# A change to a kernel

A Trainium2 kernel in raw Bass. Each change is traced through the code before it is run; then its result is given, and at the end why.

## The inputs

From the reference program:

~~~python
D_MODEL = 1024
BATCH = 1
SEQ = 1024
DEPTH = 2
DEC_BATCH = 8
DEC_SEQ = 4
PAST_LEN = 256
PAGE_SIZE = 128
N_A_LAYERS = DEPTH // 2
N_B_LAYERS = DEPTH - N_A_LAYERS
N_HEADS = 16
HEAD_DIM = D_MODEL // N_HEADS
CONV_WIDTH = 31
D_FF = 256 * math.ceil(8 * D_MODEL / (3 * 256))
Q_BLOCK = 128
LOGIT_BIAS_INIT = -6.0
RMS_EPS = 1e-6
LN_EPS = 1e-5
kernel_name = 'yoco_conformer_conv_stick_breaking_step'
_drawn_inputs = setup_inputs
def setup_inputs(seed: int = 0) -> dict:
    key = jax.random.key(seed)
    ks = jax.random.split(key, 32)
    f32 = jnp.float32
    n_pages = PAST_LEN // PAGE_SIZE
    n_used = DEC_BATCH * n_pages
    n_phys = n_used + max(1, n_used // 4)
    hd = N_HEADS * HEAD_DIM
    def nrm(k, shape, scale=1.0):
        return jax.random.normal(k, shape, f32) * scale
    page_table = jax.random.permutation(ks[5], n_phys)[:n_used].reshape(DEC_BATCH, n_pages).astype(jnp.int32)
    return {
        'x_prompt': nrm(ks[0], (BATCH, SEQ, D_MODEL)),
        'x_sample': nrm(ks[1], (DEC_BATCH, DEC_SEQ, D_MODEL)),
        'state_conv': nrm(ks[2], (N_A_LAYERS, DEC_BATCH, CONV_WIDTH - 1, D_MODEL), 0.5),
        'cache_k': nrm(ks[3], (n_phys, PAGE_SIZE, N_HEADS, HEAD_DIM)),
        'cache_v': nrm(ks[4], (n_phys, PAGE_SIZE, N_HEADS, HEAD_DIM)),
        'page_table': page_table,
        'norm_mix': 1.0 + nrm(ks[6], (DEPTH, D_MODEL), 0.02),
        'norm_ffn': 1.0 + nrm(ks[7], (DEPTH, D_MODEL), 0.02),
        'conv_w_pw1': nrm(ks[8], (N_A_LAYERS, D_MODEL, 2 * D_MODEL), D_MODEL ** -0.5),
        'conv_b_pw1': nrm(ks[9], (N_A_LAYERS, 2 * D_MODEL), 0.02),
        'conv_w_dw': nrm(ks[10], (N_A_LAYERS, CONV_WIDTH, D_MODEL), CONV_WIDTH ** -0.5),
        'conv_b_dw': nrm(ks[11], (N_A_LAYERS, D_MODEL), 0.02),
        'conv_ln_g': 1.0 + nrm(ks[12], (N_A_LAYERS, D_MODEL), 0.02),
        'conv_ln_b': nrm(ks[13], (N_A_LAYERS, D_MODEL), 0.02),
        'conv_w_pw2': nrm(ks[14], (N_A_LAYERS, D_MODEL, D_MODEL), D_MODEL ** -0.5),
        'conv_b_pw2': nrm(ks[15], (N_A_LAYERS, D_MODEL), 0.02),
        'kv_norm': 1.0 + nrm(ks[16], (D_MODEL,), 0.02),
        'w_kv': nrm(ks[17], (D_MODEL, 2 * hd), D_MODEL ** -0.5),
        'w_q': nrm(ks[18], (N_B_LAYERS, D_MODEL, hd), 0.5 * D_MODEL ** -0.5),
        'w_o': nrm(ks[19], (N_B_LAYERS, hd, D_MODEL), hd ** -0.5),
        'b_logit': LOGIT_BIAS_INIT + nrm(ks[24], (N_B_LAYERS, N_HEADS), 0.5),
        'ffn_w_gate': nrm(ks[20], (DEPTH, D_MODEL, D_FF), D_MODEL ** -0.5),
        'ffn_w_up': nrm(ks[21], (DEPTH, D_MODEL, D_FF), D_MODEL ** -0.5),
        'ffn_w_down': nrm(ks[22], (DEPTH, D_FF, D_MODEL), D_FF ** -0.5),
        'final_norm': 1.0 + nrm(ks[23], (D_MODEL,), 0.02),
    }
def setup_inputs(seed=0):
    import zlib
    import numpy as np
    out = dict(_drawn_inputs(seed))
    spreads = {}
    factors = {'cache_k': 3.433,
     'norm_ffn': 3.001,
     'conv_ln_g': 3.802,
     'conv_ln_b': 4.125,
     'kv_norm': 8.21,
     'w_q': 2.948,
     'final_norm': 8.446,
     'conv_b_pw2': 4.222}
    for name, (base, spread) in spreads.items():
        noise = np.random.default_rng([zlib.crc32(name.encode()), seed]).standard_normal(out[name].shape)
        drawn = base * np.exp(spread * noise) if base else spread * noise
        out[name] = __import__('jax').numpy.asarray(drawn.astype(out[name].dtype))
    for name, factor in factors.items():
        out[name] = (out[name] * factor).astype(out[name].dtype)
    return out
~~~

## The kernel

This version passes the check below. Parts that the changes do not touch are left out, as marked.

~~~python
from contextlib import ExitStack
import numpy as np
import concourse.bass as bass
from concourse import mybir
F32 = mybir.dt.float32
F32R = mybir.dt.float32r
I32 = mybir.dt.int32
ALU = mybir.AluOpType
ACT = mybir.ActivationFunctionType
ds = bass.ds
P = 128
D = 1024
KC = D // P
SEQ = 1024
NB, NQ = 8, 4
NS = NB * NQ
T = SEQ + NS
NTG = 3
TG = T // NTG
PT2 = SEQ - 2 * TG
FC = 2816 // P
NG = FC // 2
# ... lines 23 to 28 stand in the diff
QT = 512
CLIP = 30.0
LN_EXP_SET = 6
PARAMS = [("g_mix0", 8), ("g_ffn0", 8), ("g_kv", 8), ("g_mix1", 8), ("g_ffn1", 8), ("g_final", 8),
          ("b_pw1", 16), ("b_dw", 8), ("ln_g", 8), ("ln_b", 8), ("b_pw2", 8), ("w_dw", 8 * W)]
NPAR = sum(n for _, n in PARAMS)
# ... lines 35 to 37 left out
U_K = U_FFN0 + 3 * FC
# ... lines 39 to 42 left out
UNITS = U_FFN1 + 3 * FC
# ... lines 44 to 46 left out
def attention_steps():
    steps = []
    for e in range(2):
        for qt in range(SEQ // QT):
            top = (qt + 1) * (QT // P) - 1
            for b in range(top, -1, -1):
                c0 = max(0, P * (b - qt * (QT // P)))
                steps.append(dict(e=e, qt=qt, b=b, c0=c0, diag=b >= qt * (QT // P), first=b == top, last=b == 0,
                                  carry0=min(QT, c0 + P) if b >= qt * (QT // P) else 0))
    masks = carries = 0
    for s in steps:
        masks += s["diag"]
        carries += 0 if s["last"] else (1 if s["first"] or not s["diag"] else 2)
# ... lines 60 to 65 left out
def wait_alone(eng, semaphore, value):
    eng.wait_ge(semaphore, value)
    eng.sem_inc(PASSED[0], 1)
PASSED = [None]
def build(nc, x_t, params, wstream, conv_state, cache_kt, cache_v, page_table, bias_row, bias_dec,
          y_t, u_tail, us_tail, k_t, v_nat, q_scr):
    ctx = ExitStack()
    def sem(name):
        return ctx.enter_context(nc.semaphore(name))
# ... lines 75 to 83 left out
    par = sb("par", [P, NPAR])
    eps = sb("eps", [P, 2])
    mean_w = sb("mean_w", [P, P])
    ident = sb("ident", [P, P])
# ... lines 88 to 90 left out
    ssq = sb("ssq", [P, T])
    sq = sb("sq", [P, 2, TG])
    lnv = sb("lnv", [P, TG])
    xg = sb("xg", [P, 3, TG])
    q_dec = sb("q_dec", [P, KC, NB, 2 * NQ])
    with ExitStack() as r:
        cv = sb("cv", [P, KC, T], F32, r)
        us = sb("us", [P, KC, NB, SLOT], F32, r)
        ub = sb("ub", [P, PAD + SEQ], F32, r)
    with ExitStack() as r:
        hh = sb("hh", [P, 4, T], F32R, r)
        hl = sb("hl", [P, 4, T], F32R, r)
        sg = sb("sg", [P, 2, TG], F32, r)
        hf = sb("hf", [P, 2, TG], F32, r)
    with ExitStack() as r:
        stage = sb("stage", [P, 2, T], F32, r)
        vn = sb("vn", [P, 6, QT], F32, r)
    with ExitStack() as r:
        k_sb = sb("k_sb", [DH + 1, 2, SEQ], F32, r)
        q_sb = sb("q_sb", [DH + 1, 2, SEQ], F32, r)
        v_sb = sb("v_sb", [P, 2, SEQ // P, DH], F32, r)
        soft = sb("soft", [P, 2, QT], F32, r)
        s_sb = sb("s_sb", [P, 4, QT], F32, r)
        a_sb = sb("a_sb", [P, 3, QT], F32, r)
        carry = sb("carry", [P, 2, QT], F32, r)
    with ExitStack() as r:
        kp = sb("kp", [P, 4, KC, P], F32, r)
        vp = sb("vp", [P, 4, D], F32, r)
        kn = sb("kn", [P, KC, NS], F32, r)
        vnew = sb("vnew", [NS, D], F32, r)
        b_dec = sb("b_dec", [1, QT], F32, r)
        one_row = sb("one_row", [1, P], F32, r)
# ... lines 123 to 128 stand in the diff
    off = {}
    o = 0
    for name, n in PARAMS:
        off[name] = o
        o += n
    def pcol(name, c):
        if isinstance(c, int):
            return par[:, off[name] + c:off[name] + c + 1]
        return par[:, ds(c + off[name], 1)]
    def tgs(tg):
        return slice(tg * TG, (tg + 1) * TG)
# ... lines 140 to 148 left out
    class Norm:
        def __init__(self, name):
            self.sq = sem(name + "_sq")
            self.ssq = sem(name + "_ssq")
            self.ms = sem(name + "_ms")
            self.ln = sem(name + "_ln")
            self.rstd = sem(name + "_rstd")
            self.xg = sem(name + "_xg")
            self.hi = sem(name + "_hi")
            self.ready = sem(name + "_ready")
    n_mix0, n_ffn0, n_kv, n_ffn1, n_fin = (Norm(n) for n in ("mix0", "ffn0", "kv", "ffn1", "fin"))
    class Requant:
        def __init__(self, name):
            self.rstd = None
            self.xg, self.hi, self.ready = sem(name + "_xg"), sem(name + "_hi"), sem(name + "_ready")
    n_mix1 = Requant("mix1")
    class Glu:
# ... lines 166 to 173 stand in the diff
        sq = sem("ln_sq")
        sqr = sem("ln_sqr")
        ln = sem("ln_ln")
        rstd = sem("ln_rstd")
        y = sem("ln_y")
        act = sem("ln_act")
        hi = sem("ln_hi")
        ready = sem("ln_ready")
    class Lin:
        def __init__(self, name):
            self.done = sem(name + "_done")
            self.out = sem(name + "_out")
    l_pw2, l_k, l_v, l_q, l_o = (Lin(n) for n in ("pw2", "k", "v", "q", "o"))
    k_stored = [sem("k_stored0"), sem("k_stored1")]
    v_turn = sem("v_turn")
    v_copy = sem("v_copy")
# ... lines 190 to 206 stand in the diff
        one = sem("k_ones")
        z = sem("z_done")
        clip = sem("z_clipped")
        exp = sem("z_exp")
        ln = sem("z_ln")
        s = sem("s_done")
# ... lines 213 to 242 left out
    def _(sp):
        def load_units(first, last):
            with sp.Fori(0, (last - first) // 4) as it:
                for s in range(4):
                    u = it * 4 + (first + s)
                    wait_alone(sp, w_split, u + 1)
                    sp.dma_start(w_raw[:, s % RAW], wstream[ds(u, 1)].rearrange("a p n -> (a p) n"))\
# ... lines 250 to 257 left out
        with sp.Fori(0, H // 2) as it:
            for e in range(2):
                wait_alone(sp, Att.z, it * NSTEP + HSTEP * (e + 1))
                rows = ds(it * P + DH * e, DH)
                sp.dma_start(k_sb[0:DH, e], k_t[rows, 0:SEQ]).then_inc(Att.kq_in[e], 16)
                sp.dma_start(q_sb[0:DH, e], q_scr[rows, 0:SEQ]).then_inc(Att.kq_in[e], 16)
                sp.dma_start(q_sb[DH:DH + 1, e], bias_row[ds(it * 2 + e, 1), :]).then_inc(Att.kq_in[e], 16)
                wait_alone(sp, Att.av, it * NSTEP + HSTEP * (e + 1))
                sp.dma_start(v_sb[:, e], v_nat[0:SEQ, rows].rearrange("(b p) d -> p b d", p=P))\
# ... lines 267 to 269 left out
        sp.dma_start(kn[:], k_t[:, SEQ:T].rearrange("(c p) t -> p c t", p=P)).then_inc(Dec.new_in, 16)
        sp.dma_start(vnew[:], v_nat[SEQ:T, :]).then_inc(Dec.new_in, 16)
        sp.dma_start(b_dec[:], bias_dec).then_inc(Dec.new_in, 16)
        sp.wait_ge(Dec.page_in, 16)
        for n in range(2 * NB):
            page = sp.value_load(pages[0:1, n:n + 1], min_val=0, max_val=cache_v.shape[0] - 1)
            sp.wait_ge(Dec.kz, n + 1)
            sp.dma_start(kp[:, n % 4], cache_kt[ds(page, 1)].rearrange("a p c k -> (a p) c k"))\
              .then_inc(Dec.k_in[n % 4], 16)
        for n in range(2 * NB):
            page = sp.value_load(pages[0:1, n:n + 1], min_val=0, max_val=cache_v.shape[0] - 1)
            sp.wait_ge(Dec.pv, n + 1)
            sp.dma_start(vp[:, n % 4], cache_v[ds(page, 1)].rearrange("a k n -> (a k) n"))\
# ... lines 283 to 285 left out
    def _(pool):
        pool.sem_inc(w_split, RAW)
# ... lines 288 to 291 left out
        pool.memset(ident[:], 0.0).then_inc(const_steps, 1)
# ... lines 293 to 298 left out
        pool.memset(ub[:, 0:PAD], 0.0).then_inc(consts, 1)
# ... lines 300 to 315 left out
        tap_shape = [P, KC, NB, NQ]
        tap = q_dec[:].rearrange("p c b q -> p (c b q)").rearrange("p (n c b q) -> p n c b q", n=2, c=KC, b=NB)
        def per_chunk(cols):
            return cols.unsqueeze(2).unsqueeze(3).to_broadcast(tap_shape)
        bias = per_chunk(par[:, off["b_dw"]:off["b_dw"] + KC])
        for k in range(W):
            if k >= 2:
                pool.wait_ge(Glu.dec, 2 * k - 2)
            pool.tensor_tensor(tap[:, k % 2], us[:, :, :, k:k + NQ], per_chunk(w_all[:, :, k]), ALU.mult)\
                .then_inc(Glu.dec, 1)
            pool.wait_ge(Glu.dec, 2 * k + 1)
            pool.tensor_tensor(dec_acc, tap[:, k % 2], bias if k == 0 else dec_acc, ALU.add).then_inc(Glu.dec, 1)
        pool.wait_ge(Glu.dec, 2 * W)
# ... lines 329 to 333 left out
        def att_s(it, t):
# ... lines 335 to 338 left out
            if s["diag"]:
# ... lines 340 to 346 left out
            if s["diag"]:
                wait_alone(pool, Att.s_mask, it * NMASK + s["masks"])
                pool.tensor_copy(new[:, c0:c0 + P], tile[:, c0:c0 + P]).then_inc(Att.carry, 1)
                if not s["first"]:
                    pool.tensor_tensor(new[:, c0 + P:QT], old[:, c0 + P:QT], tile[:, c0 + P:QT], ALU.add)\
                        .then_inc(Att.carry, 1)
            else:
                pool.tensor_tensor(new, old, tile, ALU.add).then_inc(Att.carry, 1)
        def att_a(it, t):
            s, g = STEPS[t], it * NSTEP + t
            if s["diag"]:
# ... lines 358 to 365 left out
        with pool.Fori(0, H // 2) as it:
# ... lines 367 to 373 left out
        def dec_mask(done, tile):
            v = tile.rearrange("p (c b e q) -> p c b e q", c=KC, b=NB, e=2)
            for n, (base, pat, mul) in enumerate((
                    (0, [[-NQ, NB], [0, 2], [0, NQ]], 1),
                    (-1, [[NQ, NB], [0, 2], [1, NQ]], -1))):
                for c in range(KC):
                    if n:
                        pool.wait_ge(done, c + 1)
                    pool.affine_select(out=v[:, c], in_=v[:, c], compare_op=ALU.is_ge, fill=0.0, base=base,
                                       pattern=pat, channel_multiplier=mul).then_inc(done, 1)
# ... lines 384 to 389 left out
    def _(act):
        def table(set_id):
            act.add_instruction(mybir.InstLoadActFuncSet(name=nc.get_next_instruction_name(),
                                                         act_func_set_id=set_id, ins=[], outs=[]))
        for tg in range(NTG):
# ... lines 395 to 403 stand in the diff
        def square(n, j, tile):
            act.wait_ge(n.ssq, j + 1)
            act.activation(sq[:, j % 2], tile, ACT.Square).then_inc(n.sq, 1)
        def inv_rms(n, tg, bank):
            if tg:
                act.wait_ge(n.rstd, tg)
            act.wait_ge(n.ms, tg + 1)
            act.activation(lnv[:], bank[:, 0:TG], ACT.Ln, bias=eps[:, 0:1]).then_inc(n.ln, 1)
            act.wait_ge(n.ln, tg + 1)
            act.activation(rstd[:, tgs(tg)], lnv[:], ACT.Exp, scale=-0.5).then_inc(n.rstd, 1)
        def split_norm(n, tg):
            for c in range(KC):
                j = tg * KC + c
                act.wait_ge(n.xg, j + 1)
                act.activation(xh[:, c, tgs(tg)], xg[:, j % 3], ACT.Copy).then_inc(n.hi, 1)
# ... lines 419 to 422 left out
                split_norm(n, tg)
        act.wait_ge(consts, 7)
        for tg in range(NTG):
            act.wait_ge(x_in[tg], 16)
            for c in range(KC):
# ... lines 428 to 444 stand in the diff
                act.wait_ge(Glu.cen, j + 1)
                act.wait_ge(Glu.sqr, j + 1)
                act.activation(sq[:, j % 2], cv[:, c, tgs(tg)], ACT.Square).then_inc(Glu.sq, 1)
        def ln_tail(tg):
            table(LN_EXP_SET)
# ... lines 450 to 452 left out
            act.activation(lnv[:], B[tg][:, 0:TG], ACT.Ln, bias=eps[:, 1:2]).then_inc(Glu.ln, 1)
            act.wait_ge(Glu.ln, tg + 1)
            act.activation(rstd[:, tgs(tg)], lnv[:], ACT.Exp, scale=-0.5).then_inc(Glu.rstd, 1)
            for c in range(KC):
                j = tg * KC + c
                act.wait_ge(Glu.y, j + 1)
                if j >= 3:
                    act.wait_ge(Glu.ready, j - 2)
                act.activation(xg[:, j % 3], cv[:, c, tgs(tg)], ACT.Silu, bias=pcol("ln_b", c),
                               scale=pcol("ln_g", c)).then_inc(Glu.act, 1)
                act.wait_ge(Glu.act, j + 1)
                act.activation(xh[:, c, tgs(tg)], xg[:, j % 3], ACT.Copy).then_inc(Glu.hi, 1)
# ... lines 465 to 470 left out
        def residual_squares(n):
            with act.Fori(0, 2) as it:
                for u in range(4):
                    for tg in range(NTG):
                        jj = u * NTG + tg
                        act.wait_ge((l_pw2 if n is n_ffn0 else l_o).out, it * (4 * NTG) + (jj + 7))
                        wait_alone(act, n.ssq, it * (4 * NTG) + (jj + 1))
                        act.activation(sq[:, jj % 2], x[:, ds(it * 4 + u, 1), tgs(tg)], ACT.Square)\
                           .then_inc(n.sq, 1)
        residual_squares(n_ffn0)
        norm(n_ffn0, lambda tg: DN[tg % 2])
# ... lines 482 to 488 stand in the diff
                act.wait_ge(f.mul, j + 4)
                act.activation(hh[:, 2 * parity + cc, tgs(tg)], hf[:, jj % 2], ACT.Copy).then_inc(f.hi, 1)
            def group(it, parity):
                for cc in range(2):
                    for tg in range(NTG):
# ... lines 494 to 509 stand in the diff
            for c in range(KC):
                if c >= 2:
                    act.wait_ge(stored[c % 2], 16 * (c // 2))
                    if decode_read is not None:
                        act.wait_ge(decode_read, 2 * (c - 1))
                for tg in range(NTG):
                    j = c * NTG + tg
                    act.wait_ge(l.done, j + 1)
                    act.activation(stage[:, c % 2, tgs(tg)], banks[j % 6][:, 0:TG], ACT.Copy, scale=scale)\
# ... lines 519 to 521 left out
        def store_values(c):
            for i in range(3):
                n = 3 * c + i
                act.wait_ge(v_copy, n + 3)
                if i < 2:
                    act.dma_start(v_nat[i * QT:(i + 1) * QT, c * P:(c + 1) * P].rearrange("(b p) d -> p b d", p=P),
                                  vn[:, n % 6].rearrange("p (b d) -> p b d", d=P)).then_inc(v_stored[n % 6], 16)
                else:
                    act.dma_start(v_nat[SEQ:T, c * P:(c + 1) * P], vn[0:NS, n % 6, 0:P])\
                       .then_inc(v_stored[n % 6], 16)
        project_out(l_k, k_t, k_stored, 1.0, None)
        for c in range(KC):
# ... lines 534 to 537 left out
            for tg in range(NTG):
                j = c * NTG + tg
                act.wait_ge(l_v.done, j + 1)
                act.activation(stage[:, c % 2, tgs(tg)], banks[j % 6][:, 0:TG], ACT.Copy).then_inc(l_v.out, 1)
# ... lines 542 to 544 left out
        for tg in range(NTG):
# ... lines 546 to 549 left out
        def att_soft(it, t):
            s, g = STEPS[t], it * NSTEP + t
            tile = soft[:, t % 2, s["c0"]:QT]
# ... lines 553 to 555 left out
            act.activation(tile, tile, ACT.Ln, bias=1.0).then_inc(Att.ln, 1)
        def att_weights(it, t):
# ... lines 558 to 561 left out
            act.activation(a_sb[:, t % 3, c0:QT], Z[t % 4][:, c0:QT], ACT.Exp).then_inc(Att.a, 1)
        def att_out(it, t):
            s, g = STEPS[t], it * NSTEP + t
            if s["last"]:
                rows = slice(DH * s["e"], DH * s["e"] + DH)
                cols = slice(s["qt"] * QT, (s["qt"] + 1) * QT)
                wait_alone(act, Att.av, g + 1 + NSTEP)
                act.activation(xh[rows, ds(it, 1), cols], DN[s["qt"]][rows, :], ACT.Copy).then_inc(Att.o_hi, 1)
        with act.Fori(0, H // 2) as it:
# ... lines 571 to 578 left out
        for n, (i, rows) in enumerate(((2, NS), (1, P), (0, P))):
# ... lines 580 to 582 left out
            act.activation(ds_sb[0:rows, i], ds_sb[0:rows, i], ACT.Ln, bias=1.0).then_inc(Dec.ln, 1)
# ... lines 584 to 587 left out
        for e in range(2):
            rows = slice(DH * e, DH * e + DH)
            act.activation(xh[rows, :, SEQ:T].rearrange("p c (b q) -> p c b q", q=NQ),
                           DN[0][rows, :].rearrange("p (c b e q) -> p c b e q", c=KC, b=NB, e=2)[:, :, :, e],
                           ACT.Copy).then_inc(Dec.o_hi, 1)
        residual_squares(n_ffn1)
        norm(n_ffn1, lambda tg: DN[tg % 2])
        ffn(f1, n_fin)
        table(LN_EXP_SET)
        for tg in range(NTG):
            inv_rms(n_fin, tg, A[tg])
        for tg in range(NTG):
            for c in range(KC):
                act.wait_ge(n_fin.xg, tg * KC + c + 1)
                act.dma_start(y_t[c * P:(c + 1) * P, tgs(tg)], x[:, c, tgs(tg)]).then_inc(y_out, 16)
        act.wait_ge(y_out, 16 * NTG * KC)
# ... lines 604 to 619 stand in the diff
            v.wait_ge(n.sq, base + (jj + 1))
            v.wait_ge(n.ssq, base + (jj + 2))
            v.tensor_tensor(ssq[:, tgs(tg)], ssq[:, tgs(tg)], sq[:, jj % 2], ALU.add).then_inc(n.ssq, 1)
        def normalise(n, g_name, tg):
            if n.rstd is not None:
                v.wait_ge(n.rstd, tg + 1)
            for c in range(KC + 1):
                j = tg * KC + c
                if c < KC:
                    if j >= 3:
                        v.wait_ge(n.ready, j - 2)
                    v.scalar_tensor_tensor(out=xg[:, j % 3], in0=x[:, c, tgs(tg)], scalar=pcol(g_name, c),
                                           in1=rstd[:, tgs(tg)], op0=ALU.mult, op1=ALU.mult).then_inc(n.xg, 1)
                if c:
                    v.wait_ge(n.hi, j)
                    v.tensor_tensor(xl[:, c - 1, tgs(tg)], xg[:, (j - 1) % 3],
                                    xh[:, c - 1, tgs(tg)].bitcast(F32), ALU.subtract).then_inc(n.ready, 1)
        clear_ssq(n_mix0)
        for tg in range(NTG):
            for c in range(KC):
                add_square(n_mix0, tg, tg * KC + c)
        v.wait_ge(par_in, 16)
        for tg in range(NTG):
# ... lines 643 to 675 stand in the diff
                v.tensor_tensor(cv[:, c, tgs(tg)], cv[:, c, tgs(tg)], A[tg][:, 0:TG], ALU.subtract)\
                 .then_inc(Glu.cen, 1)
        def ln_scale(tg):
            v.wait_ge(Glu.rstd, tg + 1)
            for c in range(KC + 1):
                j = tg * KC + c
                if c < KC:
                    v.tensor_tensor(cv[:, c, tgs(tg)], cv[:, c, tgs(tg)], rstd[:, tgs(tg)], ALU.mult)\
                     .then_inc(Glu.y, 1)
                if c:
                    v.wait_ge(Glu.hi, j)
                    v.tensor_tensor(xl[:, c - 1, tgs(tg)], xg[:, (j - 1) % 3],
                                    xh[:, c - 1, tgs(tg)].bitcast(F32), ALU.subtract).then_inc(Glu.ready, 1)
# ... lines 689 to 694 left out
        def residual(l, n, bias):
            clear_ssq(n)
            with v.Fori(0, 2) as it:
                for u in range(4):
                    for tg in range(NTG):
                        jj = u * NTG + tg
                        xt = x[:, ds(it * 4 + u, 1), tgs(tg)].rearrange("p a t -> p (a t)")
                        v.wait_ge(l.done, it * (4 * NTG) + (jj + 1))
                        if bias:
                            v.scalar_tensor_tensor(out=xt, in0=banks[jj % 6][:, 0:TG], scalar=pcol(bias, it * 4 + u),
                                                   in1=xt, op0=ALU.add, op1=ALU.add).then_inc(l.out, 1)
                        else:
                            v.tensor_tensor(xt, banks[jj % 6][:, 0:TG], xt, ALU.add).then_inc(l.out, 1)
                        if jj:
                            add_square(n, (jj - 1) % NTG, jj - 1, it * (4 * NTG))
                add_square(n, NTG - 1, 4 * NTG - 1, it * (4 * NTG))
        residual(l_pw2, n_ffn0, "b_pw2")
        for tg in range(NTG):
            normalise(n_ffn0, "g_ffn0", tg)
        def ffn(f, n_next):
            def group(it, parity):
# ... lines 716 to 722 stand in the diff
                        v.wait_ge(f.hi, j + 3)
                        slot = 2 * parity + cc
                        v.tensor_tensor(hl[:, slot, tgs(tg)], hf[:, jj % 2], hh[:, slot, tgs(tg)].bitcast(F32),
                                        ALU.subtract).then_inc(f.lo, 1)
            def down(it):
# ... lines 728 to 734 stand in the diff
            with v.Fori(0, NG // 2) as it:
                group(it * 2 + 1, 1)
                down(it * 2)
                group(it * 2 + 2, 0)
                down(it * 2 + 1)
            clear_ssq(n_next)
# ... lines 741 to 747 stand in the diff
                        add_square(n_next, (j - 1) // KC, j - 1)
            add_square(n_next, NTG - 1, NTG * KC - 1)
        ffn(f0, n_kv)
        for tg in range(NTG):
            normalise(n_kv, "g_kv", tg)
        for c in range(KC):
            for i in range(3):
# ... lines 755 to 758 left out
                if i < 2:
                    v.tensor_copy(vn[:, n % 6, :], DN[n % 2][:, :]).then_inc(v_copy, 1)
                else:
                    v.tensor_copy(vn[0:NS, n % 6, 0:P], DN[n % 2][0:NS, 0:P]).then_inc(v_copy, 1)
        v.wait_ge(l_v.done, NTG * KC)
        for tg in range(NTG):
            normalise(n_mix1, "g_mix1", tg)
        v.wait_ge(q_zero, 1)
        for c in range(KC):
            v.wait_ge(l_q.out, 6 + NTG * (c + 1))
            for e in range(2):
                rows = slice(DH * e, DH * e + DH)
                v.tensor_copy(q_dec[rows, c, :, NQ * e:NQ * e + NQ],
                              stage[rows, c % 2, SEQ:T].rearrange("p (b q) -> p b q", q=NQ)).then_inc(q_bd, 1)
        def att_clip(it, t):
# ... lines 774 to 776 left out
            v.tensor_scalar(soft[:, t % 2, s["c0"]:QT], Z[t % 4][:, s["c0"]:QT], CLIP, None, ALU.min)\
             .then_inc(Att.clip, 1)
        def att_max(it, t):
# ... lines 780 to 782 left out
            v.tensor_tensor(s_sb[:, t % 4, s["c0"]:QT], Z[t % 4][:, s["c0"]:QT], soft[:, t % 2, s["c0"]:QT],
                            ALU.max).then_inc(Att.s, 1)
        def att_out(it, t):
            s = STEPS[t]
            if s["last"]:
                rows = slice(DH * s["e"], DH * s["e"] + DH)
                cols = slice(s["qt"] * QT, (s["qt"] + 1) * QT)
                v.wait_ge(Att.o_hi, it * 4 + (2 * s["e"] + s["qt"] + 1))
                v.tensor_tensor(xl[rows, ds(it, 1), cols].rearrange("p a t -> p (a t)"), DN[s["qt"]][rows, :],
                                xh[rows, ds(it, 1), cols].bitcast(F32).rearrange("p a t -> p (a t)"), ALU.subtract)\
                 .then_inc(Att.o_lo, 1)
        with v.Fori(0, H // 2) as it:
# ... lines 795 to 810 left out
        for e in range(2):
            rows = slice(DH * e, DH * e + DH)
            v.tensor_tensor(xl[rows, :, SEQ:T].rearrange("p c (b q) -> p c b q", q=NQ),
                            DN[0][rows, :].rearrange("p (c b e q) -> p c b e q", c=KC, b=NB, e=2)[:, :, :, e],
                            xh[rows, :, SEQ:T].bitcast(F32).rearrange("p c (b q) -> p c b q", q=NQ),
                            ALU.subtract).then_inc(Dec.o_lo, 1)
        residual(l_o, n_ffn1, None)
        for tg in range(NTG):
            normalise(n_ffn1, "g_ffn1", tg)
        ffn(f1, n_fin)
        for tg in range(NTG):
            v.wait_ge(n_fin.rstd, tg + 1)
            for c in range(KC):
                v.scalar_tensor_tensor(out=x[:, c, tgs(tg)], in0=x[:, c, tgs(tg)], scalar=pcol("g_final", c),
                                       in1=rstd[:, tgs(tg)], op0=ALU.mult, op1=ALU.mult).then_inc(n_fin.xg, 1)
    @block.tensor
# ... lines 827 to 839 stand in the diff
            out = bank[:, 0:TG]
            first = True
            for k in range(KC):
                if ready is not None:
                    pe.wait_ge(ready[0], ready[1] + k + 1)
                w = slice(k * P, (k + 1) * P)
                for i, (a, b) in enumerate(((wh, xh), (wh, xl), (wl, xh))):
                    mm = pe.matmul(out, a[:, slot, w], b[:, k, tgs(tg)], start=(k == 0 and i == 0),
                                   stop=(k == KC - 1 and i == 2))
                    if first and release:
                        mm.then_inc(w_done, 1)
                    first = False
            if done is not None:
                mm.then_inc(done, 1)
        def mean_square(n, tg, bank, count):
            pe.wait_ge(n.ssq, 2 + count)
            pe.matmul(bank[:, 0:TG], mean_w[:], ssq[:, tgs(tg)], start=True, stop=True).then_inc(n.ms, 1)
        def linear(l, first_unit, ready):
            with pe.Fori(0, 2) as it:
                for u in range(4):
                    unit_ready(it * 4 + (first_unit + u))
                    for tg in range(NTG):
                        jj = u * NTG + tg
                        pe.wait_ge(l.out, it * (4 * NTG) + (jj + 1))
                        project((first_unit + u) % RING, tg, banks[jj % 6], l.done, tg == 0,
                                (ready, tg * KC) if ready is not None and u == 0 else None)
        pe.wait_ge(consts, 7)
        for tg in range(NTG):
            mean_square(n_mix0, tg, A[tg], (tg + 1) * KC)
        with pe.Fori(0, KC // 2) as it:
            for u in range(2):
                unit_ready(it * 4 + 2 * u)
                unit_ready(it * 4 + (2 * u + 1))
                for tg in range(NTG):
                    pe.wait_ge(Glu.out, it * (2 * NTG) + (u * NTG + tg + 1))
# ... lines 875 to 883 stand in the diff
                mm = pe.matmul(A[tg][:, 0:TG], mean_w[:], cv[:, c, tgs(tg)], start=(c == 0), stop=(c == KC - 1))
                if c == KC - 1:
                    mm.then_inc(Glu.mean, 1)
        for tg in range(NTG):
            for c in range(KC):
                pe.wait_ge(Glu.sq, tg * KC + c + 1)
                pe.matmul(B[tg][:, 0:TG], mean_w[:], sq[:, (tg * KC + c) % 2], start=(c == 0), stop=(c == KC - 1))\
                  .then_inc(Glu.sqr, 1)
        def residual_linear(l, first_unit, ready, n):
            linear(l, first_unit, ready)
            for tg in range(NTG):
                if tg == 2:
                    pe.wait_ge(n.ln, 1)
                mean_square(n, tg, DN[tg % 2], (KC - 1) * NTG + tg + 1)
        residual_linear(l_pw2, U_PW2, Glu.ready, n_ffn0)
        def ffn(f, first_unit, n_in, n_next):
            def gate_up(it, unit, parity, ready):
                for cc in range(2):
                    unit_ready(unit + 2 * cc)
# ... lines 903 to 914 stand in the diff
                    for i, (a, b) in enumerate(((wh, hh), (wh, hl), (wl, hh))):
                        mm = pe.matmul(DN[n % 2][:, 0:TG], a[:, s + c // 4, w], b[:, 2 * parity + kk, tgs(tg)],
                                       start=first, stop=(kk == 1 and i == 2))
                        if first and release:
                            mm.then_inc(w_done, 1)
# ... lines 920 to 926 stand in the diff
                    for tg in range(NTG):
                        down_tile(s, parity, c, tg, c * NTG + tg, it, c % 4 == 0 and tg == 0)
            s0 = first_unit % RING
            first_slot = {0: s0}
            gate_up(0, first_unit, 0, n_in.ready)
            with pe.Fori(0, NG // 2) as it:
                base = it * 12 + (first_unit + 4)
                first_slot = {1: s0, 0: (s0 + 2) % RING}
                gate_up(it * 2 + 1, base, 1, None)
                down(it * 2, base + 4, s0, 0)
                gate_up(it * 2 + 2, base + 6, 0, None)
                down(it * 2 + 1, base + 10, (s0 + 2) % RING, 1)
# ... lines 939 to 945 stand in the diff
                    down_tile(s0, 0, c, tg, tg * KC + c, NG - 1, release)
                if tg:
                    mean_square(n_next, tg - 1, A[tg - 1], tg * KC)
            mean_square(n_next, NTG - 1, A[NTG - 1], NTG * KC)
        ffn(f0, U_FFN0, n_ffn0, n_kv)
        linear(l_k, U_K, n_kv.ready)
        for c in range(KC):
            unit_ready(U_V + c)
            for tg in range(NTG):
# ... lines 955 to 958 left out
                project((U_V + c) % RING, tg, banks[j % 6], l_v.done, tg == 0)
            pe.wait_ge(l_v.out, 6 + NTG * (c + 1))
            for i in range(3):
                n = 3 * c + i
                pe.wait_ge(v_copy, n + 1)
                for b in range(4 * i, min(4 * i + 4, 9)):
                    rows = min(P, T - b * P)
                    mm = pe.transpose(DN[n % 2][0:rows, (b % 4) * P:(b % 4 + 1) * P],
                                      stage[:, c % 2, b * P:b * P + rows], ident[:])
                mm.then_inc(v_turn, 1)
        with pe.Fori(0, 2) as it:
            for u in range(4):
                unit_ready(it * 4 + (U_Q + u))
                for tg in range(NTG):
                    jj = u * NTG + tg
                    pe.wait_ge(l_q.out, it * (4 * NTG) + (jj + 1))
                    if jj < 6:
                        pe.wait_ge(l_v.out, 24 + jj + 1)
                    project((U_Q + u) % RING, tg, banks[jj % 6], l_q.done, tg == 0,
                            (n_mix1.ready, tg * KC) if u == 0 else None)
        def att_z(it, t):
# ... lines 980 to 985 left out
            pe.matmul(Z[t % 4][:, c0:QT], k_sb[:, e, s["b"] * P:(s["b"] + 1) * P],
                      q_sb[:, e, s["qt"] * QT + c0:(s["qt"] + 1) * QT], start=True, stop=True)\
              .then_inc(Att.z, 1)
        def att_cum(it, t):
# ... lines 990 to 992 left out
            if not s["first"]:
                pe.wait_ge(Att.carry, it * NCARRY + STEPS[t - 1]["carries"])
                pe.matmul(Z[t % 4][:, cr:QT], neg_one[:], carry[:, t % 2, cr:QT], start=False, stop=True,
                          skip_group_check=True)
            if s["diag"]:
                pe.wait_ge(Att.s_mask, it * NMASK + s["masks"])
            pe.matmul(Z[t % 4][:, c0:QT], neg_tri[:], s_sb[:, t % 4, c0:QT], start=False, stop=True,
                      skip_group_check=True).then_inc(Att.cum, 1)
        def att_av(it, t):
# ... lines 1002 to 1007 left out
            if s["diag"]:
# ... lines 1009 to 1012 left out
            pe.matmul(DN[s["qt"]][rows, c0:QT], v_sb[:, e, s["b"], :], a_sb[:, t % 3, c0:QT],
                      start=s["first"], stop=s["last"], skip_group_check=True).then_inc(Att.av, 1)
        pe.wait_ge(Att.one, 1)
        with pe.Fori(0, H // 2) as it:
# ... lines 1017 to 1028 left out
        for n in range(2 * NB):
            b, j = divmod(n, 2)
            pe.wait_ge(Dec.k_in[n % 4], 16 * (n // 4 + 1))
            for c in range(KC):
                cols = slice(c * NB * 8 + b * 8, c * NB * 8 + b * 8 + 8)
                mm = pe.matmul(Z[j][:, cols], kp[:, n % 4, c], q_dec[:, c, b], start=False, stop=True,
                               skip_group_check=True)
            mm.then_inc(Dec.kz, 1)
        for c in range(KC):
            mm = pe.matmul(Z[2][0:NS, c * 64:(c + 1) * 64], kn[:, c, :], q_dec[:, c].rearrange("p b q -> p (b q)"),
                           start=False, stop=True, skip_group_check=True)
        mm.then_inc(Dec.z, 1)
# ... lines 1041 to 1056 left out
        for n in range(2 * NB):
            b, j = divmod(n, 2)
            pe.wait_ge(Dec.v_in[n % 4], 16 * (n // 4 + 1))
            for c in range(KC):
                cols = slice(c * NB * 8 + b * 8, c * NB * 8 + b * 8 + 8)
                mm = pe.matmul(DN[0][:, cols], vp[:, n % 4, c * P:(c + 1) * P], da_sb[:, j, cols], start=False,
                               stop=True, skip_group_check=True)
            mm.then_inc(Dec.pv, 1)
# ... lines 1065 to 1079 left out
def kernel(x_prompt, x_sample, state_conv, cache_k, cache_v, page_table, norm_mix, norm_ffn, conv_w_pw1, conv_b_pw1,
# ... lines 1081 to 1103 left out
    ins = {
# ... lines 1105 to 1114 left out
    outs = {"y_t": (D, T), "u_tail": (KC, P, PAD), "us_tail": (P, KC, NB, SLOT), "k_t": (D, T), "v_nat": (T, D)}
    nc = bacc.Bacc("TRN2", target_bir_lowering=False, num_devices=1)
    ins = {name: np.ascontiguousarray(v) for name, v in ins.items()}
# ... lines 1118 to 1124 left out
    u_tail = r["u_tail"].reshape(D, PAD).T
    us = r["us_tail"][..., NQ:].transpose(2, 3, 1, 0).reshape(NB, PAD, D)
# ... lines 1127 to 1131 left out
~~~

## The check

Each version is built for the chip and then run in the instruction-level simulator with its race detector on. The run must end, and the outputs must be finite and agree with the reference within bounds. A version can fail by a data race, a semaphore race, a deadlock, NaN or inf, wrong values, a read of memory that it has not written, or a refusal by the build. The simulator fills memory that was never written with NaN and refuses most reads of bytes that still belong to an earlier tile.

## Change 1, to the kernel above

~~~diff
--- before.py
+++ after.py
@@ -23,6 +23,9 @@
 H, DH = 16, 64
 W = 31
 PAD = W - 1
+PE_TAPS = 6
+DVE_TAPS = W - PE_TAPS
+CONV_OPS = 2 * DVE_TAPS
 SLOT = PAD + NQ
 RMS_EPS, LN_EPS = 1e-6, 1e-5
 RAW, RING = 2, 4
@@ -123,6 +126,8 @@
         pages = sb("pages", [1, 2 * NB], I32, r)
         ds_sb = sb("ds_sb", [P, 3, QT], F32, r)
     da_sb = ds_sb
+    ubs = [ub, ssq]
+    diag = xg[:].rearrange("p a t -> p (a t)")[:, 0:PE_TAPS * P].rearrange("p (k n) -> p k n", n=P)
     banks = [ctx.enter_context(nc.psum_tensor(f"bank{i}", [P, 512], F32)) for i in range(8)]
     A, B, DN = banks[0:3], banks[3:6], banks[6:8]
     Z = banks[0:4]
@@ -166,8 +171,12 @@
         done = sem("glu_done")
         sig = sem("glu_sig")
         out = sem("glu_out")
+        diag = sem("conv_diag")
+        taps = sem("conv_taps")
+        init = sem("conv_init")
         conv = sem("conv_step")
-        saved = sem("conv_saved")
+        saved = [sem("conv_saved0"), sem("conv_saved1")]
+        dec_saved = sem("conv_dec_saved")
         dec = sem("conv_dec")
         mean = sem("ln_mean")
         cen = sem("ln_cen")
@@ -190,17 +199,20 @@
     v_stored = [sem(f"v_stored{i}") for i in range(6)]
     q_stored = [sem("q_stored0"), sem("q_stored1")]
     q_zero = sem("q_zero")
+    ub_pad = sem("ub_pad")
     q_bd = sem("q_bd")
     class Ffn:
-        def __init__(self, name):
-            self.up = sem(name + "_up")
-            self.silu = sem(name + "_silu")
-            self.mul = sem(name + "_mul")
-            self.hi = sem(name + "_hi2")
-            self.lo = sem(name + "_lo2")
-            self.down = sem(name + "_down")
-            self.add = sem(name + "_add")
-    f0, f1 = Ffn("f0"), Ffn("f1")
+        up = sem("ffn_up")
+        silu = sem("ffn_silu")
+        mul = sem("ffn_mul")
+        hi = sem("ffn_hi")
+        lo = sem("ffn_lo")
+        down = sem("ffn_down")
+        add = sem("ffn_add")
+        def __init__(self, index):
+            self.hidden = index * FC * NTG
+            self.outs = index * NG * KC * NTG
+    f0, f1 = Ffn(0), Ffn(1)
     class Att:
         kq_in = [sem("kq_in0"), sem("kq_in1")]
         v_in = [sem("v_in0"), sem("v_in1")]
@@ -395,9 +407,9 @@
             act.dma_start(x[:, :, tgs(tg)], x_t[:, tgs(tg)].rearrange("(c p) t -> p c t", p=P)).then_inc(x_in[tg], 16)
         act.dma_start(par[:], params).then_inc(par_in, 16)
         act.dma_start(us[:], conv_state).then_inc(us_in, 16)
-        act.sem_inc(Glu.saved, 16)
-        act.sem_inc(f0.hi, 2)
-        act.sem_inc(f1.hi, 2)
+        act.sem_inc(Glu.saved[0], 16)
+        act.sem_inc(Glu.saved[1], 16)
+        act.sem_inc(Ffn.hi, 2)
         act.sem_inc(Att.a, 4)
         for l in (l_k, l_v, l_q):
             act.sem_inc(l.out, 6)
@@ -428,17 +440,30 @@
                 square(n_mix0, tg * KC + c, x[:, c, tgs(tg)])
         norm(n_mix0, lambda tg: A[tg])
         act.wait_ge(par_in, 16)
-        with act.Fori(0, KC) as it:
-            for tg in range(NTG):
-                j = it * NTG + tg
-                act.wait_ge(Glu.done, j + 1)
-                wait_alone(act, Glu.out, j + 3)
-                act.activation(sq[:, tg % 2], B[tg][:, 0:TG], ACT.Sigmoid, bias=pcol("b_pw1", it + KC))\
-                   .then_inc(Glu.sig, 1)
-            act.wait_ge(Glu.out, it * NTG + (3 + NTG))
-            act.dma_start(u_tail[ds(it, 1)].rearrange("a p n -> (a p) n"), ub[:, SEQ:SEQ + PAD])\
-               .then_inc(Glu.saved, 16)
-        act.dma_start(us_tail, us[:]).then_inc(Glu.saved, 16)
+        act.wait_ge(n_mix0.ready, NTG * KC)
+        with act.Fori(0, KC // 2) as it:
+            for u in range(2):
+                c = it * 2 + u
+                wait_alone(act, Glu.taps, c + 1)
+                for k in range(PE_TAPS):
+                    mm = act.activation(diag[:, k], ident[:], ACT.Copy,
+                                        scale=par[:, ds(c * W + (off["w_dw"] + DVE_TAPS + k), 1)])
+                mm.then_inc(Glu.diag, 1)
+                for tg in range(NTG):
+                    j = it * (2 * NTG) + (u * NTG + tg)
+                    act.wait_ge(Glu.done, j + 1)
+                    wait_alone(act, Glu.out, j + 3)
+                    act.activation(sq[:, tg % 2], B[tg][:, 0:TG], ACT.Sigmoid, bias=pcol("b_pw1", c + KC))\
+                       .then_inc(Glu.sig, 1)
+                wait_alone(act, Glu.out, it * (2 * NTG) + (u * NTG + 3 + NTG))
+                act.dma_start(u_tail[ds(c, 1)].rearrange("a p n -> (a p) n"), ubs[u][:, SEQ:SEQ + PAD])\
+                   .then_inc(Glu.saved[u], 16)
+                wait_alone(act, Glu.taps, c + 2)
+                for h in range(2):
+                    ins = act.activation(cv[:, ds(c, 1), h * QT:(h + 1) * QT].rearrange("p a t -> p (a t)"), DN[h][:],
+                                         ACT.Identity, bias=pcol("b_dw", c))
+                ins.then_inc(Glu.init, 1)
+        act.dma_start(us_tail, us[:]).then_inc(Glu.dec_saved, 16)
         def ln_squares(tg):
             for c in range(KC):
                 j = tg * KC + c
@@ -482,7 +507,7 @@
         def ffn(f, n_next):
             def tile(it, cc, parity, tg):
                 jj = cc * NTG + tg
-                j = it * 6 + jj
+                j = it * 6 + (f.hidden + jj)
                 act.wait_ge(f.up, j + 1)
                 act.wait_ge(f.mul, j + 2)
                 act.activation(sg[:, jj % 2], A[tg][:, 0:TG], ACT.Silu).then_inc(f.silu, 1)
@@ -494,16 +519,18 @@
                         tile(it, cc, parity, tg)
             group(0, 0)
             with act.Fori(0, NG // 2) as it:
-                act.wait_ge(f.down, it * 48 + 1)
+                act.wait_ge(f.down, it * 48 + (f.outs + 1))
                 group(it * 2 + 1, 1)
-                act.wait_ge(f.down, it * 48 + 25)
+                act.wait_ge(f.down, it * 48 + (f.outs + 25))
                 group(it * 2 + 2, 0)
             for tg in range(NTG):
                 for c in range(KC):
                     j = tg * KC + c
-                    act.wait_ge(f.add, 2 + 24 * (NG - 1) + j + 1)
+                    act.wait_ge(f.add, f.outs + 2 + 24 * (NG - 1) + j + 1)
                     square(n_next, j, x[:, c, tgs(tg)])
-        act.wait_ge(Glu.saved, 16 * (KC + 2))
+        act.wait_ge(Glu.dec_saved, 16)
+        for n in range(2):
+            act.wait_ge(Glu.saved[n], 16 * (KC // 2 + 1))
         ffn(f0, n_kv)
         norm(n_kv, lambda tg: A[tg])
         def project_out(l, out, stored, scale, decode_read):
@@ -604,16 +631,15 @@
     @block.vector
     def _(v):
         v.sem_inc(Glu.out, 3)
-        v.sem_inc(Glu.conv, W)
+        v.sem_inc(Glu.conv, 2 * CONV_OPS)
         v.sem_inc(Att.s, 2)
         v.sem_inc(l_pw2.out, 6)
         v.sem_inc(l_o.out, 6)
         v.sem_inc(v_copy, 2)
         v.sem_inc(Att.o_lo, 2)
-        for f in (f0, f1):
-            v.sem_inc(f.mul, 3)
-            v.sem_inc(f.add, 2)
-            v.sem_inc(f.lo, 2)
+        v.sem_inc(Ffn.mul, 3)
+        v.sem_inc(Ffn.add, 2)
+        v.sem_inc(Ffn.lo, 2)
         def clear_ssq(n):
             v.memset(ssq[:], 0.0).then_inc(n.ssq, 2)
         def add_square(n, tg, jj, base=0):
@@ -643,33 +669,48 @@
             normalise(n_mix0, "g_mix0", tg)
         v.wait_ge(us_in, 16)
         v.wait_ge(consts, 7)
-        with v.Fori(0, KC) as it:
+        v.memset(ssq[:, 0:PAD], 0.0).then_inc(ub_pad, 1)
+        v.wait_ge(ub_pad, 1)
+        def glu_rows(half, u):
+            c = half * 2 + u
             for tg in range(NTG):
-                v.wait_ge(Glu.sig, it * NTG + (tg + 1))
+                v.wait_ge(Glu.sig, c * NTG + (tg + 1))
                 if tg == 0:
-                    v.wait_ge(Glu.saved, it * 16 + 16)
-                    v.wait_ge(Glu.conv, it * W + W)
+                    v.wait_ge(Glu.saved[u], half * 16 + 16)
+                    v.wait_ge(Glu.conv, c * CONV_OPS + CONV_OPS)
                 n = TG if tg < NTG - 1 else PT2
-                ins = v.scalar_tensor_tensor(out=ub[:, PAD + tg * TG:PAD + tg * TG + n], in0=A[tg][:, 0:n],
-                                             scalar=pcol("b_pw1", it), in1=sq[:, tg % 2, 0:n],
+                ins = v.scalar_tensor_tensor(out=ubs[u][:, PAD + tg * TG:PAD + tg * TG + n], in0=A[tg][:, 0:n],
+                                             scalar=pcol("b_pw1", c), in1=sq[:, tg % 2, 0:n],
                                              op0=ALU.add, op1=ALU.mult)
                 if tg == NTG - 1:
+                    row = us[:, c, :, PAD:SLOT] if isinstance(c, int) else \
+                        us[:, ds(c, 1), :, PAD:SLOT].rearrange("p a b q -> p (a b) q")
                     ins = v.scalar_tensor_tensor(
-                        out=us[:, ds(it, 1), :, PAD:SLOT].rearrange("p a b q -> p (a b) q"),
-                        in0=A[tg][:, PT2:TG].rearrange("p (b q) -> p b q", q=NQ), scalar=pcol("b_pw1", it),
+                        out=row, in0=A[tg][:, PT2:TG].rearrange("p (b q) -> p b q", q=NQ), scalar=pcol("b_pw1", c),
                         in1=sq[:, tg % 2, PT2:TG].rearrange("p (b q) -> p b q", q=NQ), op0=ALU.add, op1=ALU.mult)
                 ins.then_inc(Glu.out, 1)
-            v.wait_ge(Glu.out, it * NTG + (3 + NTG))
-            out = cv[:, ds(it, 1), 0:SEQ].rearrange("p a t -> p (a t)")
-            for k in range(W):
-                tap = par[:, ds(it * W + (off["w_dw"] + k), 1)]
-                if k == 0:
-                    v.tensor_scalar(out, ub[:, 0:SEQ], tap, pcol("b_dw", it), ALU.mult, ALU.add)\
-                     .then_inc(Glu.conv, 1)
-                else:
-                    v.wait_ge(Glu.conv, it * W + (W + k))
-                    v.scalar_tensor_tensor(out=out, in0=ub[:, k:k + SEQ], scalar=tap, in1=out,
+        def conv(half, u):
+            c = half * 2 + u
+            v.wait_ge(Glu.init, c + 1)
+            for k in range(DVE_TAPS):
+                tap = par[:, off["w_dw"] + c * W + k:off["w_dw"] + c * W + k + 1] if isinstance(c, int) else \
+                    par[:, ds(c * W + (off["w_dw"] + k), 1)]
+                for h in range(2):
+                    out = cv[:, c, h * QT:(h + 1) * QT] if isinstance(c, int) else \
+                        cv[:, ds(c, 1), h * QT:(h + 1) * QT].rearrange("p a t -> p (a t)")
+                    if k:
+                        v.wait_ge(Glu.conv, c * CONV_OPS + (2 * CONV_OPS + 2 * k + h - 1))
+                    v.scalar_tensor_tensor(out=out, in0=ubs[u][:, h * QT + k:h * QT + k + QT], scalar=tap, in1=out,
                                            op0=ALU.mult, op1=ALU.add).then_inc(Glu.conv, 1)
+        glu_rows(0, 0)
+        with v.Fori(0, KC // 2 - 1) as it:
+            glu_rows(it, 1)
+            conv(it, 0)
+            glu_rows(it + 1, 0)
+            conv(it, 1)
+        glu_rows(KC // 2 - 1, 1)
+        conv(KC // 2 - 1, 0)
+        conv(KC // 2 - 1, 1)
         def ln_centre(tg):
             v.wait_ge(Glu.mean, tg + 1)
             for c in range(KC):
@@ -716,7 +757,7 @@
                 for cc in range(2):
                     for tg in range(NTG):
                         jj = cc * NTG + tg
-                        j = it * 6 + jj
+                        j = it * 6 + (f.hidden + jj)
                         v.wait_ge(f.silu, j + 1)
                         v.wait_ge(f.lo, j + 1)
                         v.tensor_tensor(hf[:, jj % 2], B[tg][:, 0:TG], sg[:, jj % 2], ALU.mult).then_inc(f.mul, 1)
@@ -728,7 +769,7 @@
                 for c in range(KC):
                     for tg in range(NTG):
                         n = c * NTG + tg
-                        v.wait_ge(f.down, it * 24 + (n + 2))
+                        v.wait_ge(f.down, it * 24 + (f.outs + n + 2))
                         v.tensor_tensor(x[:, c, tgs(tg)], DN[n % 2][:, 0:TG], x[:, c, tgs(tg)], ALU.add)\
                          .then_inc(f.add, 1)
             group(0, 0)
@@ -741,7 +782,7 @@
             for tg in range(NTG):
                 for c in range(KC):
                     j = tg * KC + c
-                    v.wait_ge(f.down, (NG - 1) * 24 + j + 2)
+                    v.wait_ge(f.down, f.outs + (NG - 1) * 24 + j + 2)
                     v.tensor_tensor(x[:, c, tgs(tg)], DN[j % 2][:, 0:TG], x[:, c, tgs(tg)], ALU.add)\
                      .then_inc(f.add, 1)
                     if j:
@@ -827,13 +868,13 @@
     def _(pe):
         pe.sem_inc(w_done, RING)
         pe.sem_inc(Glu.sqr, 2)
+        pe.sem_inc(Glu.taps, 1)
         pe.sem_inc(Att.z, NSTEP)
         pe.sem_inc(Att.av, NSTEP)
         pe.sem_inc(Att.cum, 3)
         pe.sem_inc(Dec.kz, 4)
         pe.sem_inc(Dec.pv, 4)
-        for f in (f0, f1):
-            pe.sem_inc(f.down, 1)
+        pe.sem_inc(Ffn.down, 1)
         def unit_ready(u):
             pe.wait_ge(w_split, u + (1 + RAW))
         def project(slot, tg, bank, done, release, ready=None):
@@ -875,9 +916,17 @@
                     ready = (n_mix0.ready, tg * KC) if u == 0 else None
                     project(2 * u, tg, A[tg], None, tg == 0, ready)
                     project(2 * u + 1, tg, B[tg], Glu.done, tg == NTG - 1)
+                pe.wait_ge(Glu.diag, it * 2 + (u + 1))
+                pe.wait_ge(Glu.out, it * (2 * NTG) + (u * NTG + NTG + 3))
+                for h in range(2):
+                    for k in range(PE_TAPS):
+                        at = h * QT + DVE_TAPS + k
+                        mm = pe.matmul(DN[h][:], diag[:, k], ubs[u][:, at:at + QT], start=(k == 0),
+                                       stop=(k == PE_TAPS - 1))
+                mm.then_inc(Glu.taps, 1)
         pe.wait_ge(Glu.out, 3 + NTG * KC)
         for c in range(KC):
-            pe.wait_ge(Glu.conv, (c + 2) * W)
+            pe.wait_ge(Glu.conv, (c + 3) * CONV_OPS)
             if c == 0:
                 pe.wait_ge(Glu.dec, 2 * W)
             for tg in range(NTG):
@@ -903,12 +952,12 @@
                     unit_ready(unit + (2 * cc + 1))
                     for tg in range(NTG):
                         jj = cc * NTG + tg
-                        pe.wait_ge(f.mul, it * 6 + (jj + 1))
+                        pe.wait_ge(f.mul, it * 6 + (f.hidden + jj + 1))
                         s = (first_slot[parity] + 2 * cc) % RING
                         project(s, tg, A[tg], None, tg == 0, (ready, tg * KC) if cc == 0 and ready else None)
                         project(s + 1, tg, B[tg], f.up, tg == NTG - 1)
             def down_tile(s, parity, c, tg, n, it, release):
-                pe.wait_ge(f.add, it * 24 + (n + 1))
+                pe.wait_ge(f.add, it * 24 + (f.outs + n + 1))
                 first = True
                 for kk in range(2):
                     w = slice(((c % 4) * 2 + kk) * P, ((c % 4) * 2 + kk + 1) * P)
@@ -920,7 +969,7 @@
                         first = False
                 mm.then_inc(f.down, 1)
             def down(it, unit, s, parity):
-                pe.wait_ge(f.lo, it * 6 + 8)
+                pe.wait_ge(f.lo, it * 6 + (f.hidden + 8))
                 for c in range(KC):
                     if c % 4 == 0:
                         unit_ready(unit + c // 4)
@@ -939,7 +988,7 @@
             unit = first_unit + 3 * FC - 2
             unit_ready(unit)
             unit_ready(unit + 1)
-            pe.wait_ge(f.lo, (NG - 1) * 6 + 8)
+            pe.wait_ge(f.lo, f.hidden + (NG - 1) * 6 + 8)
             for tg in range(NTG):
                 for c in range(KC):
                     release = (tg == 0 and c == 0) or (tg == NTG - 1 and c == KC // 2)
~~~

### Trace

**Step 1. The hunks in order.**
- Constants: `PE_TAPS = 6`, `DVE_TAPS = 25`, `CONV_OPS = 50`.
- Views: `ubs = [ub, ssq]`; `diag` is 768 columns of `xg`.
- Glu: new `diag`, `taps`, `init`, `dec_saved`; `saved` becomes a pair; `ub_pad` is new.
- Ffn: one semaphore set shared by `f0` and `f1`, with offsets `hidden` and `outs`.
- ACT initial increments: both `saved`, `Ffn.hi`.
- ACT conv loop: builds `diag`, does the sigmoids, stores `u_tail` from `ubs[u]`, moves `DN[h]` to `cv`.
- ACT ffn: offsets; the wait on the stores is split in three.
- DVE: initial counts; `glu_rows` and `conv` pipelined over the two buffers; ffn offsets.
- PE: tap matmuls into `DN[h]`; LN wait on `Glu.conv`; ffn offsets.

**Step 2. Do the views fit?** `T = 1056`, `TG = 352`, `PT2 = 320`. `ssq` has 1056 columns and the largest index is 512+30+512 = 1054. `xg` flattens to 1056, and `diag` takes 768. Rows written are 30..381, 382..733 and 734..1053. In bounds.

**Step 3. Is the pad of `ssq` free and written first?** DVE runs `normalise(n_mix0, ...)` for every tg, waiting `n.rstd` to 3. That follows `n.ms` from PE, so the PE reads of `ssq` have ended. Then `v.memset(ssq[:, 0:PAD], 0.0).then_inc(ub_pad, 1)` and a wait. The `ub` pad still comes from Pool under `consts`, awaited by DVE and PE. Both pads are ready.

**Step 4. `diag` in `xg`.** ACT waits `n_mix0.ready` 24, the last DVE subtract that reads `xg`. For c=0, `Glu.taps` 1 is preloaded. For c=1 it needs 2, so the matmuls of c=0 have read `diag`. For c=7 it needs 8, and after that `wait_alone(act, Glu.taps, c + 2)` needs 9. The later Silu write into `xg` therefore follows the last tap read. Scale column `off + c*W + 25 + k` matches tap k+25, and the moving operand starts at `h*512 + 25 + k`. A diagonal stationary matrix times the rows gives the per-channel product; the operands are fp32 in SBUF and the output fills one bank.

**Step 5. Banks `DN`.** PE writes `DN[0]` and `DN[1]` with `start=(k == 0)` for each bank, 512 columns each, one `taps` increment at the end. ACT waits c+2 before reading. PE at c+1 waits `Glu.diag` c+2, incremented by an ACT instruction behind the `Identity` reads in ACT's FIFO. Every c is ordered. The last read is ordered before PE's later `DN` use through `Glu.init`, DVE's conv and PE's `Glu.conv` wait. Copy and Identity are filler functions in every table set, as the Trainium skill's "ScalarE: Activation LUTs" page says.

**Step 6. DVE rows and conv counts.** `Glu.conv` starts at 100. `glu_rows` waits 50(c+1): c=0 wants 50, c=1 wants 100, c=2 wants 150 (conv of c=0 done), c=7 wants 400 (conv 0..5 done, the last loop trip ends with c=5). Within conv, op (k,h) waits 50c+100+2k+h-1: exactly the op k-1 on the same half. PE's LN wait 50(c+3) is the end of conv c. Counts agree.

The old DVE wait on `Glu.out` before the taps is gone. Does DVE read its own rows too soon? It waits `Glu.init` c+1; ACT reached that after `Glu.out` 3c+6, and PE's taps also needed it. The read after write is covered.

**Step 7. Reuse of row buffers inside the loop.** `ubs[u]` is rewritten two channels later. PE's tap reads: sigmoid c+1 follows the ACT wait on taps c, and DVE waits `Glu.sig`. The tail store: DVE waits `Glu.saved[u]` at 16·half+16, so half=1 needs 32 and half=3 needs 64, that is, three stores. Each semaphore has one store in flight. The store for half 3 raises it to 80, and no `glu_rows` waits for that.

**Step 8. Cycle?** ACT c: diag, sigmoids, then waits taps c. PE c: project, waits diag c and rows c. DVE does rows c before conv c-1, and conv c-1 needs init c-1, already done. No engine waits on its own later work. The first channel has all preloads; the last two convs follow the loop. No deadlock seen.

**Step 9. Shared Ffn semaphores.** `hidden = 66` is 11 groups of 6; `outs = 264` is 11·24. Preloads 3, 2, 2, 2, 1 are given once. For `f1`, `f.up` waits from 67, `f.mul` from 67 on PE against 3+66 = 69 present, `f.lo` 66+8, `f.down` 264+1 or more. All waits shown carry the offset.

**Step 10. Who frees `ssq` after the last channel?** Channel 7 (u=1, half 3) lies in `ssq`. ACT issues the DMA `u_tail[ds(c, 1)] ... ubs[u][:, SEQ:SEQ + PAD]`, reading `ssq[:, 1024:1054]`, with `Glu.saved[1]` going from 64 to 80 on completion. The waits for 80: `act.wait_ge(Glu.saved[n], 16 * (KC // 2 + 1))`, on ACT only, after `residual_squares(n_ffn0)` and `norm(n_ffn0, ...)`.

The next write to `ssq` is on DVE: `residual(l_pw2, n_ffn0, "b_pw2")` begins with `clear_ssq(n)`, `v.memset(ssq[:], 0.0)`, covering columns 1024..1053. Before it DVE waits on rstd, hi and the like. Those prove ACT went past the DMA's issue, not that the DMA finished; the Trainium skill's "DMA: Bandwidth & Descriptors" page gives only the full completion count as proof that a DMA is finished.

Could ACT's wait still come first? No: ACT's squares need l_pw2 outputs and `n.ssq`, which `clear_ssq` itself raises, so the memset always precedes that wait. With `ub` alone the late wait sufficed, since the tensors that reuse `ub`'s bytes are written after it; `ssq` is written before it. DVE lines 689 to 694 are left out, but they are unchanged, and an old wait on `Glu.saved` there would now name a list. The finding: a DMA read and a DVE write of the same SBUF bytes with no order.

**Step 11. Remaining places.** `us_tail` reads `us` under `dec_saved`, awaited before the ffn that overlays it; Pool only reads `us`. `ub`'s last store has the same late wait, ahead of the writes that reuse its bytes. `cv` init writes 0:1024, Pool's decode columns lie beyond.

**Step 12. Weighing.** The memset against the last tail store is unordered on every schedule, though the store would usually end long before in time. A detector that follows semaphores is expected to report it; one that looked only at overlap in time would not. Values, counts and build rules otherwise hold, so the forecast is a data race on `ssq`.

Verdict before the run: it fails with a data race (chance of passing: 17 in 100).

### Result

The version failed with a data race.

~~~text
RaceCondition: Single-core race (core 0)
WRITE(ssq) without proper synchronization with prior op READ(ssq) that updates conv_saved1 to 80, but this WRITE only waited on conv_saved1 >= 64. The prior op is SDMA packets on HWDGE queue of Activation (qActDynamicHW) engines 0,1,2,3,4,5,6,7,8,9,10,11,12,13,14,15 (#12 on engine 0).
Prior Instruction I-1717 : ACT DMACopy out=[dt.float32@u_tail_set:R[Activation_tmp_1715][[30, 128], [1, 30]], R64[Activation_bcreg1_lo:Activation_bcreg1_hi]] in=[dt.float32@ssq_set+1024:[[1056, 128], [1, 30]], R64[Activation_bcreg1_lo:Activation_bcreg1_hi]] queue=qActDynamicHW mode=Copy oob_is_err=True cce_op=AluOpType.bypass single_packet=False ant_dge_precooked=True  update:S[conv_saved1]+=16
Current Instruction I-4944 : DVE Memset out=[dt.float32@ssq_set:[[1056, 128], [1, 1056]]] mode=Const constant=0  update:S[ffn0_ssq]+=2
~~~

## Trying a fix

Step 10 found this fault: READ(ssq) is its tail store I-1717, which brings conv_saved1 to 80, and WRITE(ssq) is the clear_ssq memset I-4944, covered only by the wait for 64 in `glu_rows`. The repair is to make DVE wait for 80 before that memset.

~~~diff
--- before.py
+++ after.py
@@ -750,4 +750,5 @@
                             add_square(n, (jj - 1) % NTG, jj - 1, it * (4 * NTG))
                 add_square(n, NTG - 1, 4 * NTG - 1, it * (4 * NTG))
+        v.wait_ge(Glu.saved[1], 16 * (KC // 2 + 1))
         residual(l_pw2, n_ffn0, "b_pw2")
         for tg in range(NTG):
~~~

The preload of 16 and four stores of 16 give exactly 80, so the memset follows the last tail store. ACT issues that store inside its conv loop and needs nothing from clear_ssq to do so, so the new wait closes no cycle. The ub store keeps its late wait ahead of the writes that reuse its bytes. What remains is a second race that the first report hid, likely only in left-out lines or the shared Ffn counts. A pass is expected. Chance of passing: 87 in 100.

The patched version passed the check.

The run confirms that the wait for the full count orders the last tail store before the memset, and that the added wait closes no cycle; the patched version was not run on a chip. The patch cures the fault and keeps the whole change. It gives up only the overlap of a late store with DVE's work from the memset on. The printed code shows no other place to mend.

## Why change 1 failed

The rule that decides the case is that a DMA's read of a buffer is shown to be over by its full completion count, and that an engine which next writes the buffer with nothing that shows the read over races with it; here DVE had only waited for 64 of `conv_saved1`, not 80. The check enforces it, and the Trainium skill's "DMA: Bandwidth & Descriptors" page agrees. Before the change the `u_tail` stores read only `ub`, and ACT's late wait stood ahead of the writes that reuse its bytes.

A chip is open to the same fault: a late store could write zeros, or the sums of squares added after them, into `u_tail`, although much work lies between, so it would be rare (not run).

The trace in hindsight. The forecast of the change was right, and step 10 decided it.

Step 2 is off by one in "the largest index is 512+30+512 = 1054": 1054 is the end of the slice, and the largest index read is 1053. Its finding that the views fit is not touched.

Step 10 leaned in passing on left-out DVE lines; the message settles that no wait for 80 stands there. The second race that the try spoke of, in left-out lines or in the shared Ffn counts, did not appear: the patched version passed, which settles this for the simulator only.

To carry over. When a change lends an existing buffer to a second use with DMA stores out of it, find the next writer of that buffer on every engine and check that it is ordered after the last store's full completion count, by its own wait or through another engine's, and not only after the count that sufficed inside the loop.
